# A change to a kernel

A Trainium2 kernel in Tile. Each change is traced through the code before it is run; then its result is given, and at the end why.

## The inputs

From the reference program:

~~~python
D_MODEL = 1024
BATCH = 1
SEQ = 1024
DEPTH = 2
EPS = 1e-6
MEM_LEN = 256
N_BRANCH = 4
A_WIDTH = 256
A_GROUPS = 4
A_GROUP_DIM = A_WIDTH // A_GROUPS
A_CHUNK = 128
B_HEADS = 8
B_NOPE = 64
B_ROPE = 32
B_QK_DIM = B_NOPE + B_ROPE
B_VDIM = 64
B_Q_RANK = 768
B_KV_RANK = 256
B_WIDTH = B_HEADS * B_VDIM
ATTN_BLOCK = 128
ROPE_THETA = 10000.0
C_WIDTH = 256
C_GROUP = 16
C_GROUPS = C_WIDTH // C_GROUP
C_STATE = 64
M_HEADS = 4
M_HEAD_DIM = 64
M_WIDTH = M_HEADS * M_HEAD_DIM
IN_SIZES = (A_WIDTH, A_WIDTH, A_WIDTH,
            B_Q_RANK, B_KV_RANK, B_ROPE, B_WIDTH,
            C_WIDTH, C_WIDTH,
            M_WIDTH, M_WIDTH,
            N_BRANCH * D_MODEL)
IN_WIDTH = sum(IN_SIZES)
kernel_name = "hybrid_gated_gmlp_mla_s5_memxattn"
~~~

The reference program's inputs, by name, type and shape:

~~~text
x: float32 [1, 1024, 1024]
mem: float32 [1, 256, 1024]
positions: int32 [1, 1024]
norm_g: float32 [2, 1024]
w_in: float32 [2, 1024, 7456]
b_merge: float32 [2, 4096]
a_norm_g: float32 [2, 256]
a_w_s: float32 [2, 4, 128, 128]
a_b_s: float32 [2, 4, 128]
b_q_norm_g: float32 [2, 768]
b_kv_norm_g: float32 [2, 256]
b_w_uq: float32 [2, 768, 768]
b_w_ukv: float32 [2, 256, 1024]
b_qk_g_q: float32 [2, 96]
b_qk_g_k: float32 [2, 96]
c_a_re: float32 [2, 16, 64]
c_a_im: float32 [2, 16, 64]
c_log_dt: float32 [2, 16]
c_b_re: float32 [2, 16, 64, 16]
c_b_im: float32 [2, 16, 64, 16]
c_c_re: float32 [2, 16, 16, 64]
c_c_im: float32 [2, 16, 16, 64]
c_d: float32 [2, 256]
c_w_glu: float32 [2, 256, 256]
c_b_glu: float32 [2, 256]
m_norm_g: float32 [2, 1024]
m_w_kv: float32 [2, 1024, 512]
m_qk_g_q: float32 [2, 64]
m_qk_g_k: float32 [2, 64]
w_br_a: float32 [2, 256, 1024]
w_br_b: float32 [2, 512, 1024]
w_br_c: float32 [2, 256, 1024]
w_br_m: float32 [2, 256, 1024]
w_out: float32 [2, 1024, 1024]
~~~

## The kernel

This version passes the check below. Parts that the changes do not touch are left out, as marked.

~~~python
import math
from contextlib import ExitStack
import concourse.bass as bass
import concourse.tile as tile
from concourse import mybir
from concourse.masks import make_identity
F32 = mybir.dt.float32
F32R = mybir.dt.float32r
BF16 = mybir.dt.bfloat16
I32 = mybir.dt.int32
AF = mybir.ActivationFunctionType
ALU = mybir.AluOpType
AX = mybir.AxisListType
MUL, ADD, SUB = ALU.mult, ALU.add, ALU.subtract
P = 128
D = 1024
S = 1024
EPS = 1e-6
NEG = -1.0e30
TWO_PI = 2.0 * math.pi
C1 = 6.28125
C2 = 1.9350051879882812e-3
C3 = TWO_PI - C1 - C2
MAGIC = 12582912.0
GELU_C = math.sqrt(2.0 / math.pi)
GELU_A = 0.044715
QK_SCALE = 96.0 ** -0.5
M_SCALE = 64.0 ** -0.5
B_CKV, B_CQ, B_CIN, B_BG, B_MG, B_CG, B_AU, B_AG, B_MQ, B_MRG = 0, 2, 8, 10, 14, 16, 18, 20, 22, 24
BR_KT = (2, 4, 2, 2)
BR_OFF = (0, 2, 6, 8)
CONSTS = (("norm_g", 8), ("b_merge", 32), ("gq_norm", 6), ("gkv_norm", 2), ("b_glu", 2), ("gm_norm", 8), ("gmq", 1), ("gmk", 1),
          ("b_s", 4), ("c_d", 16), ("c_a_re", 8), ("c_a_im", 8), ("c_log_dt", 8), ("gq_nope", 1), ("gk_nope", 1),
          ("gq_x1", 1), ("gq_x2", 1), ("gk_rope", 32))
class Trunk:
    def __init__(self, ctx, tc, a, out, depth):
        self.tc, self.nc, self.a, self.out, self.L = tc, tc.nc, a, out, depth
        mk = lambda **k: ctx.enter_context(tc.tile_pool(**k))
# ... lines 39 to 48 left out
        self.nid = 0
    def _n(self, base):
        self.nid += 1
        return f"{base}_{self.nid}"
    def U(self, base="u", dt=F32):
        n = self._n(base)
        return self.up.tile([P, 1024], dt, tag="u", name=n)
    def C(self, shape, base, dt=F32):
        n = self._n(base)
        return self.cp.tile(shape, dt, tag=n, name=n)
    def ss(self, n, base="s"):
        assert n <= 64
        t = self.sp.tile([P, 64], F32, tag="ss", name=self._n(base))
        return t[:, :n]
    def mm(self):
        return self.pmm.tile([P, 1024], F32, tag="mm", name=self._n("mm"))
    def tr(self):
        return self.ptr.tile([P, 512], F32, tag="tr", name=self._n("tr"))
    def pv(self):
        return self.ppv.tile([P, 512], F32, tag="pv", name=self._n("pv")) if self.ppv else self.tr()
    def psum(self, ctx, first):
        mk = lambda n, b: ctx.enter_context(self.tc.tile_pool(name=n, bufs=b, space=bass.MemoryType.PSUM))
        self.pbg = mk("pbg", 2 if first else 1)
        self.ppv = None if first else mk("ppv", 1)
    def tt(self, out, x, y, op, eng=None):
        (eng or self.nc.vector).tensor_tensor(out=out, in0=x, in1=y, op=op)
    def ts(self, out, x, s1, op0, s2=None, op1=None, eng=None):
        kw = {} if op1 is None else {"op1": op1}
        (eng or self.nc.vector).tensor_scalar(out=out, in0=x, scalar1=s1, scalar2=s2, op0=op0, **kw)
    def stt(self, out, x, s, y, op0, op1):
        self.nc.vector.scalar_tensor_tensor(out=out, in0=x, scalar=s, in1=y, op0=op0, op1=op1)
    def act(self, out, x, f, **k):
        self.nc.scalar.activation(out, x, f, **k)
    def split(self, hi, lo, src, gain=None, sub_eng=None):
        if gain is None:
            self.act(hi, src, AF.Copy)
            self.tt(lo, src, hi.bitcast(F32), SUB, eng=sub_eng)
        elif isinstance(gain, float):
            self.act(hi, src, AF.Copy, scale=gain)
            self.stt(lo, src, gain, hi.bitcast(F32), MUL, SUB)
        else:
            self.act(hi, src, AF.Identity, scale=gain)
            self.stt(lo, src, gain, hi.bitcast(F32), MUL, SUB)
    def rsqrt(self, x, n):
        y, h, t = self.ss(n, "ry"), self.ss(n, "rh"), self.ss(n, "rt")
        self.ts(y.bitcast(I32), x.bitcast(I32), 1, ALU.arith_shift_right)
        self.ts(y.bitcast(I32), y.bitcast(I32), -1, MUL, 0x5F3759DF, ADD)
        self.ts(h, x, -0.5, MUL)
        for _ in range(3):
            self.tt(t, y, y, MUL)
            self.tt(t, t, h, MUL)
            self.stt(y, t, 1.5, y, ADD, MUL)
        return y
    def sincos(self, sin, cos, x, n, tmp):
        k, r, b = tmp
        self.ts(k, x, 1.0 / TWO_PI, MUL, MAGIC, ADD)
        self.ts(k, k, MAGIC, SUB)
        self.stt(r, k, -C1, x, MUL, ADD)
        self.stt(r, k, -C2, r, MUL, ADD)
        self.stt(r, k, -C3, r, MUL, ADD)
        self.ts(r, r, math.pi, ALU.min, -math.pi, ALU.max)
        self.act(sin, r, AF.Sin)
        self.stt(b, r, -1.0, r, MUL, ALU.max)
        self.act(cos, b, AF.Sin, scale=-1.0, bias=self.half_pi)
    def wsplit(self, ap, n, gains=None, keep=False, bg=False, raw=None, eng=None):
        raw = (self.wraw(bg) if raw is None else raw)[:, :n]
        self.nc.sync.dma_start(out=raw, in_=ap)
        hi, lo = (self.U("wkh", F32R), self.U("wkl", F32R)) if keep else self.wpair(bg)
        if gains is None:
            self.nc.vector.tensor_copy(hi[:, :n], raw)
            self.tt(lo[:, :n], raw, hi[:, :n].bitcast(F32), SUB, eng=eng or self.nc.gpsimd)
        else:
            m = n // len(gains)
            for k, g in enumerate(gains):
                sl = slice(k * m, (k + 1) * m)
                self.split(hi[:, sl], lo[:, sl], raw[:, sl], gain=g)
        return hi, lo
    def spread(self, out, rows):
        for k in range(2):
            self.nc.sync.dma_start(out=out[k * 64:k * 64 + 64], in_=rows[k:k + 1].to_broadcast([64, S]))
    def wraw(self, bg=False):
        if bg:
            return self.bp.tile([P, 1024], F32, tag="br", bufs=1, name=self._n("br"))
        return self.wp.tile([P, 1024], F32, tag="wr", name=self._n("wr"))
    def wpair(self, bg=False):
        pool, x = (self.bp, "b") if bg else (self.wp, "w")
        return [pool.tile([P, 1024], F32R, tag=x + t, name=self._n(x + t)) for t in "hl"]
    def mmr(self, out, lhsT, rhs, start, stop):
        self.nc.tensor.matmul(out, lhsT, rhs, start=start, stop=stop)
    def block(self, w, xs, nkt):
        ps = self.mm()
        self.block_into(ps, w, 0, xs, nkt)
        return ps
    def block_into(self, ps, w, woff, xs, nkt, kts=None):
        hi, lo = w
        for kt in kts or range(nkt):
            sl = slice(woff + kt * P, woff + (kt + 1) * P)
            xh, xl = xs[kt]
            for j, (wa, xa) in enumerate(((hi, xh), (hi, xl), (lo, xh))):
                for h in range(2):
                    self.mmr(ps[:, h * 512:(h + 1) * 512], wa[:, sl], xa[:, h * 512:(h + 1) * 512],
                             kt == 0 and j == 0, kt == nkt - 1 and j == 2)
    def half_block(self, ps, w, xs, hs):
        hi, lo = w
        for kt in range(8):
            sl = slice(kt * P, (kt + 1) * P)
            xh, xl = xs[kt]
            self.mmr(ps, hi[:, sl], xh[:, hs], kt == 0, False)
            self.mmr(ps, hi[:, sl], xl[:, hs], False, False)
            self.mmr(ps, lo[:, sl], xh[:, hs], False, kt == 7)
    def cm(self, l, bi, xs):
        return self.block(self.wsplit(self.a["w_cm"][l, bi], 1024), xs, 8)
    def load_consts(self):
        a, L = self.a, self.L
        n = a["consts"].shape[1]
        pk = self.C([P, n], "consts")
        self.nc.sync.dma_start(out=pk, in_=a["consts"])
        at = 0
        for name, w in CONSTS:
            setattr(self, name, pk[:, at:at + w * L])
            at += w * L
        self.invf = pk[:, at:at + 16]
        self.invf_col = pk[:, at + 16:at + 17]
    def setup(self):
        nc, a, L = self.nc, self.a, self.L
        C = self.C
        self.ident = C([P, P], "ident")
        make_identity(nc, self.ident)
        self.identb = C([P, P], "identb", BF16)
        make_identity(nc, self.identb)
        self.ones = C([P, 1], "ones")
        nc.vector.memset(self.ones, 1.0)
        self.onesr = C([P, P], "onesr", F32R)
        nc.vector.tensor_copy(self.onesr, self.ones.to_broadcast([P, P]))
        self.zerob = C([P, P], "zerob", BF16)
        nc.gpsimd.memset(self.zerob, 0.0)
        self.maskb = C([P, P], "maskb", BF16)
        nc.gpsimd.memset(self.maskb, 0.0)
        nc.gpsimd.affine_select(out=self.maskb, in_=self.maskb, pattern=[[-1, P]], compare_op=ALU.is_ge,
                                fill=NEG, base=0, channel_multiplier=1)
        self.half_pi = C([P, 1], "hpi")
        nc.gpsimd.memset(self.half_pi, math.pi / 2)
        cols = self.U("cols")
        nc.gpsimd.memset(cols[:, 0:36], 0.0)
        self.sel2 = C([P, 2], "sel2")
        for sel, n, w in ((cols[:, 6:8], 2, 64),):
            nc.gpsimd.memset(sel, 1.0)
            nc.gpsimd.affine_select(out=sel, in_=sel, pattern=[[-w, n]], compare_op=ALU.is_ge, fill=0.0,
                                    base=0, channel_multiplier=1)
            nc.gpsimd.affine_select(out=sel, in_=sel, pattern=[[w, n]], compare_op=ALU.is_ge, fill=0.0,
                                    base=w - 1, channel_multiplier=-1)
        nc.vector.reduce_sum(out=cols[:, 16:24], in_=self.ident.rearrange("p (f h) -> p h f", f=16), axis=AX.X)
        nc.gpsimd.memset(cols[:, 34:35], 1.0)
        nc.vector.tensor_copy(self.sel2, cols[:, 6:8])
        self.selr = C([P, 36], "selr", F32R)
        nc.vector.tensor_copy(self.selr, cols[:, 0:36])
        self.cscr = self.dp.tile([256, 8, P], F32, name="cscr")
        self.yscr = self.dp.tile([256, 8, P], F32, name="yscr")
        self.gscr = self.dp.tile([2, P, S], F32, name="gscr")
        self.qscr = self.dp.tile([2, P, S], F32, name="qscr")
        self.xscr = self.dp.tile([8, P, S], F32, name="xscr")
        self.kscr = self.dp.tile([96, 8, S], F32, name="kscr")
        self.vscr = self.dp.tile([8, P, 8, 64], F32, name="vscr")
        self.q2scr = self.dp.tile([96, 8, S], F32, name="q2scr")
        self.rkscr = self.dp.tile([64, P], F32, name="rkscr")
        self.tabscr = self.dp.tile([2, P, S], F32, name="tabscr")
        self.ybscr = self.dp.tile([4, P, S], F32, name="ybscr")
        self.bgscr = self.dp.tile([len(BG), P, S], F32, name="bgscr")
        self.ysscr = self.dp.tile([8, P, S], F32, name="ysscr")
        self.riscr = self.dp.tile([6, 16, P], F32, name="riscr")
        self.ymscr = self.dp.tile([2, P, S], F32, name="ymscr")
    def setup_tables(self):
        nc, a, L = self.nc, self.a, self.L
        C = self.C
# ... lines 223 to 227 left out
        self.shscr = self.dp.tile([P, S], F32, name="shscr")
# ... lines 229 to 301 left out
    def make_xg(self, l, c, xt):
        hi, lo = self.U(f"xh{c}", F32R), self.U(f"xl{c}", F32R)
        self.split(hi, lo, xt, gain=self.norm_g[:, l * 8 + c:l * 8 + c + 1])
        if c == 0:
            self.xacc = self.wraw(True)
            self.xg = []
            if l == 0:
                self.tt(self.xacc, xt, xt, MUL, eng=self.nc.gpsimd)
            else:
                self.act(self.xacc, xt, AF.Square)
        else:
            sq = self.U("xsq")
            self.act(sq, xt, AF.Square)
            self.tt(self.xacc, self.xacc, sq, ADD, eng=self.nc.gpsimd)
        self.xg.append((hi, lo))
    def tok_sums(self, acc, nt=8):
        ps = self.pv()
        for t in range(nt):
            self.nc.tensor.matmul(ps[:, t:t + 1], acc[:, t * P:(t + 1) * P], self.ones, start=True, stop=True)
        return ps[:, :nt]
    def inv_rms(self, sums, n, width, pre=None):
        m = self.ss(n, "ms")
        if pre is None:
            self.ts(m, sums, 1.0 / width, MUL, EPS, ADD)
            return self.rsqrt(m, n)
        q = self.ss(n, "q")
        self.tt(q, pre, pre, MUL)
        self.tt(m, sums, q, MUL)
        self.ts(m, m, 1.0 / width, MUL, EPS, ADD)
        r = self.rsqrt(m, n)
        self.tt(r, r, pre, MUL)
        return r
    def keep(self, src, n, base):
        t = self.lp.tile([P, n], F32, tag=base, name=self._n(base))
        self.nc.vector.tensor_copy(t, src)
        return t
    def x_stats(self):
        self.rs = self.keep(self.inv_rms(self.tok_sums(self.xacc), 8, D), 8, "rs")
    def x_rows(self):
        hi, lo = self.U("dgh", F32R), self.U("dgl", F32R)
        v = lambda x: x.rearrange("p (t j) -> p t j", t=8)
        wide = lambda x: x.unsqueeze(2).to_broadcast([P, 8, P])
        ident = self.ident.unsqueeze(1).to_broadcast([P, 8, P])
        rh = self.ss(8, "rsh").bitcast(F32R)
        rl = self.ss(8, "rsl")
        nc = self.nc
        nc.vector.tensor_copy(rh, self.rs)
        self.tt(rl, self.rs, rh.bitcast(F32), SUB)
        self.tt(v(hi), ident, wide(rh.bitcast(F32)), MUL)
        self.tt(v(lo), ident, wide(rl), MUL)
        ps = self.mm()
        for h in range(2):
            hs = slice(h * 512, (h + 1) * 512)
            self.mmr(ps[:, hs], self.onesr, hi[:, hs], True, False)
            self.mmr(ps[:, hs], self.onesr, lo[:, hs], False, True)
        self.rsb = self.U("rsb")
        self.act(self.rsb, ps, AF.Copy)
    def s5_small(self, l):
        nc, a = self.nc, self.a
# ... lines 361 to 386 left out
    def s5_tables(self, l, q):
# ... lines 388 to 409 left out
        cst = hv(self.U("cst"))
# ... lines 411 to 417 left out
        ps = self.pv()
# ... lines 419 to 422 left out
        G = gs[:, q * 128:(q + 1) * 128]
        self.act(G, ps[:, 0:128], AF.Copy)
        mst, shift = self.U("mst"), self.U("shift")
# ... lines 426 to 433 left out
        ph = hv(self.U("ph"))
# ... lines 435 to 463 left out
    def s5_input(self, l):
        w = self.wcin if l == 0 else [self.wsplit(self.a["w_cm"][l, B_CIN + b], 1024) for b in range(2)]
        ps = [self.mm() for _ in range(2)]
        for kt in range(8):
            for b in range(2):
                self.block_into(ps[b], w[b], 0, self.xg, 8, (kt,))
        res = []
        for b in range(2):
            cr = self.U("cr")
            self.act(cr, ps[b], AF.Copy)
            res.append(cr)
        return res
    def s5_spread(self, cin):
        for b, cr in enumerate(cin):
            ct = self.U("ct")
            self.tt(ct.rearrange("p (s j) -> p j s", s=8), cr.rearrange("p (j s) -> p j s", s=8),
                    self.rsb.rearrange("p (j s) -> p j s", s=8), MUL)
            self.nc.sync.dma_start(out=self.cscr[b * P:(b + 1) * P].rearrange("c s j -> c (s j)"), in_=ct)
    def s5_scan(self, l, q, tabs):
        nc = self.nc
        cst, wst, mst, (c, s) = tabs
        su = self.U("su")
        U8 = su.rearrange("p (g j) -> p g j", g=8)
        nc.sync.dma_start(out=su, in_=self.cscr.rearrange("(g c) s j -> c s g j", c=16)[:, :, q * 8:q * 8 + 8, :])
        hv = lambda z: (z[:, 0:512], z[:, 512:1024])
        ps = self.mm()
# ... lines 490 to 502 left out
        self.tt(a2, a2, a1, SUB)
        for p4 in range(4):
            pr = 4 * q + p4
            sl = slice(p4 * P, (p4 + 1) * P)
            r = self.r8[:, l * 8 + pr:l * 8 + pr + 1].to_broadcast([P, P])
            nc.vector.tensor_tensor_scan(out=a1[:, sl], data0=r, data1=a0[:, sl], initial=0.0, op0=MUL, op1=ADD)
            nc.vector.tensor_tensor_scan(out=a3[:, sl], data0=r, data1=a2[:, sl], initial=0.0, op0=MUL, op1=ADD)
        xr, xi = hv(self.U("sx"))
        self.tt(a0, a1, c, MUL)
        self.tt(a2, a3, s, MUL)
        self.tt(xr, a0, a2, SUB)
        self.tt(a0, a1, s, MUL)
        self.tt(a2, a3, c, MUL)
        self.tt(xi, a0, a2, ADD)
        y = self.U("sy")
        for q4 in range(2):
            ps = self.tr()
            for k in range(4):
                g8 = q4 * 4 + k
                g = q * 8 + g8
                p4, ph = g8 // 2, slice((g % 2) * 64, (g % 2) * 64 + 64)
                o = ps[:, k * P:(k + 1) * P]
                nc.tensor.matmul(o, mst[:, g8 * P:(g8 + 1) * P], U8[:, g8, :], start=True, stop=False)
                nc.tensor.matmul(o[:, 1:P], cst[0][ph, p4 * P:(p4 + 1) * P], xr[ph, p4 * P:p4 * P + 127], start=False, stop=False)
                nc.tensor.matmul(o[:, 1:P], cst[1][ph, p4 * P:(p4 + 1) * P], xi[ph, p4 * P:p4 * P + 127], start=False, stop=True)
                self.stt(y[:, g8 * P:(g8 + 1) * P], U8[:, g8, :], self.c_d[:, l * 16 + g:l * 16 + g + 1], o, MUL, ADD)
        nc.sync.dma_start(out=self.yscr.rearrange("(g c) s j -> c s g j", c=16)[:, :, q * 8:q * 8 + 8, :], in_=y)
    def s5_glu(self, l):
        nc = self.nc
        yg, ys = [], []
        for b in range(2):
            y, tmp = self.U("yc"), self.U("gct")
            nc.sync.dma_start(out=y, in_=self.yscr[b * P:(b + 1) * P].rearrange("c s j -> c (s j)"))
            self.gelu2(y, y, tmp)
            hi, lo = self.U("gch", F32R), self.U("gcl", F32R)
            self.split(hi, lo, y, gain=0.5)
            yg.append((hi, lo))
            ys.append(y)
        w = self.wsplit(self.a["c_w_glu"][l], 512)
        for b in range(2):
            ps = self.mm()
            self.block_into(ps, w, b * 256, yg, 2)
            sg = self.U("glu")
            self.act(sg, ps, AF.Tanh, scale=0.5, bias=self.bg_half[:, l * 2 + b:l * 2 + b + 1])
            self.stt(sg, sg, 1.0, ys[b], ADD, MUL)
            nc.sync.dma_start(out=self.gscr[b], in_=sg)
    def mem_kv(self, l):
        nc, a = self.nc, self.a
        mh, ml, msum = [], [], []
        mrd = self.U("mrd")
        for h in range(2):
# ... lines 554 to 556 left out
            self.split(hi, lo, raw)
            sq = self.U("msq")
            self.act(sq, raw, AF.Square)
            rd = mrd[:, h * 256:(h + 1) * 256]
            nc.vector.reduce_sum(out=rd, in_=sq.rearrange("p (b m) -> p m b", b=4), axis=AX.X)
            mh.append(hi)
            ml.append(lo)
            msum.append(rd)
        self.tt(msum[0], msum[0], msum[1], ADD)
        rsm = self.keep(self.inv_rms(self.tok_sums(msum[0], 2), 2, D), 2, "rsm")
        ps = self.mm()
        for c in range(4):
            gains = [self.gm_norm[:, l * 8 + 2 * c + k:l * 8 + 2 * c + k + 1] for k in range(2)]
            wh, wl = self.wsplit(a["m_w_kv"][l, c], 1024, gains)
            for k in range(2):
                kt = 2 * c + k
                for j, (xa, wa) in enumerate(((mh, wh), (ml, wh), (mh, wl))):
                    for mt in range(2):
                        self.mmr(ps[:, mt * 512:(mt + 1) * 512],
                                 xa[kt // 4][:, (kt % 4) * 256 + mt * P:(kt % 4) * 256 + (mt + 1) * P],
                                 wa[:, k * 512:(k + 1) * 512], kt == 0 and j == 0, kt == 7 and j == 2)
        pv = ps.rearrange("p (t w) -> p t w", t=2)
        sq = self.U("ksq")
        sqv = sq[:, 0:512].rearrange("p (t w) -> p t w", t=2)
        self.act(sqv, pv[:, :, 0:256], AF.Square)
        ssk = self.ss(8, "ssk")
        nc.vector.reduce_sum(out=ssk.rearrange("p (t h) -> p t h", t=2),
                             in_=sqv.rearrange("p t (h d) -> p t h d", h=4), axis=AX.X)
        pre = self.ss(8, "pre")
# ... lines 586 to 603 left out
        nc.gpsimd.memset(kl[64:128].bitcast(F32), 0.0)
        for hh in range(2):
            hs = slice(hh * 64, hh * 64 + 64)
            src = pst[hs].rearrange("p (q m) -> p q m", q=2)
            d = lambda t, r: t[r].rearrange("p (q h m) -> p h q m", q=2, h=2)[:, hh]
            for r in (slice(0, 64), slice(64, 128)):
                self.act(d(k2, r), src, AF.Identity, scale=g[hs])
            self.stt(d(kl, slice(0, 64)), src, g[hs], d(k2, slice(0, 64)).bitcast(F32), MUL, SUB)
    def mq_stage(self, l):
        nc = self.nc
        ssm, sqs = self.ss(32, "ssm"), []
        for p in range(2):
            ps = self.cm(l, B_MQ + p, self.xg)
            sq = self.U("mqsq")
            self.act(sq, ps, AF.Square)
            q = self.U("mq")
            self.ts(q, ps, self.gmq[:, l:l + 1], MUL)
            nc.sync.dma_start(out=self.qscr[p], in_=q)
            sqs.append(sq)
        for p in range(2):
            nc.vector.tensor_copy(ssm.rearrange("p (t h) -> p t h", t=8)[:, :, 2 * p:2 * p + 2], self.head_sums(sqs[p], self.sel2, 2))
        pre = self.ss(32, "pre")
        nc.vector.tensor_copy(pre.rearrange("p (t h) -> p t h", t=8), self.rs.unsqueeze(2).to_broadcast([P, 8, 4]))
        r = self.inv_rms(ssm, 32, 64, pre)
        self.mqs = self.lp.tile([P, 32], F32, tag="mqs", name=self._n("mqs"))
        self.ts(self.mqs, r, M_SCALE, MUL)
    def krope(self, l):
# ... lines 631 to 637 left out
        ps = self.mm()
        for kt in range(8):
            xh, xl = self.xg[kt]
            for h in range(2):
                hs = slice(h * 512, (h + 1) * 512)
                if kt:
                    self.mmr(ps[0:32, hs], w[:, kt, 0], xl[:, hs], False, False)
# ... lines 645 to 649 left out
        pt = self.tr()
# ... lines 651 to 658 left out
        self.sspe = self.lp.tile([P, 8], F32, tag="sspe", name=self._n("sspe"))
        nc.vector.reduce_sum(out=self.sspe, in_=k2, axis=AX.X)
        self.krot = self.lp.tile([P, 8, 32], F32, tag="krot", name=self._n("krot"))
# ... lines 662 to 666 left out
    def rope_key_tables(self, l):
        rt = self.U("rt")[:, 0:512].rearrange("p (n t a f) -> p n t a f", n=2, t=8, a=2)
        g = self.gk_rope[:, l * 32:(l + 1) * 32]
        res = []
        for k, tab in enumerate((self.cos, self.sin)):
            for h in range(2):
                self.tt(rt[:, k, :, h, :], tab.rearrange("p (t f) -> p t f", t=8),
                        g[:, h * 16:h * 16 + 16].unsqueeze(1).to_broadcast([P, 8, 16]), MUL)
            res.append(rt[:, k].rearrange("p t a f -> p t (a f)"))
        return res
    def rope_query_setup(self):
        nc = self.nc
        c, s = self.U("ropec"), self.U("ropes")
        pos, x = self.U("pos", I32), self.U("ang")
        nc.sync.dma_start(out=pos, in_=self.a["pos_b"])
        nc.vector.tensor_copy(x, pos)
        self.ts(x, x, self.invf_col, MUL)
        self.sincos(s, c, x, S, [self.U("rk"), self.U("rr"), self.U("rb")])
        for k, t in enumerate((c, s)):
            nc.sync.dma_start(out=self.tabscr[k], in_=t)
    def rope_query_tables(self):
        res = []
        for k in range(2):
            t = self.U("ropet")
            self.nc.sync.dma_start(out=t, in_=self.tabscr[k])
            res.append(t)
        return res
    def latents(self, l, first, n, base, gain, between=()):
        res = []
        for b in range(n):
            ps = self.cm(l, first + b, self.xg)
            if b < len(between):
                for f in between[b]:
                    f()
            hi, lo = self.U(f"{base}h{b}", F32R), self.U(f"{base}l{b}", F32R)
            if b == 0:
                acc = self.U(base + "acc")
                self.act(acc, ps, AF.Square)
            else:
                sq = self.U(base + "sq")
                self.act(sq, ps, AF.Square)
                self.tt(acc, acc, sq, ADD, eng=self.nc.gpsimd)
            self.split(hi, lo, ps, gain=gain[:, l * n + b:l * n + b + 1])
            res.append((hi, lo))
        return res, acc
    def head_sums(self, sq, sel, n):
        ps = self.pv()
        for t in range(8):
            self.nc.tensor.matmul(ps[:, t * n:(t + 1) * n], sq[:, t * P:(t + 1) * P], sel, start=True, stop=True)
        return ps[:, 0:8 * n].rearrange("p (t h) -> p t h", t=8)
    def q_stage(self, l, qacc):
        nc = self.nc
        c, s = self.rope_query_tables()
        w = lambda b: self.wsplit(self.a["b_w_uq"][l, b], 768)
        g = [t[:, l:l + 1] for t in (self.gq_x1, self.gq_x2)]
        dst = self.q2scr
# ... lines 723 to 725 left out
        t1, o2 = s, c
        self.stt(o1, ps1, g[0], c, MUL, MUL)
        self.stt(t2, ps1, g[0], s, MUL, MUL)
        self.stt(t1, ps2, g[1], s, MUL, MUL)
        self.stt(o2, ps2, g[1], c, MUL, MUL)
        self.tt(o1, o1, t1, SUB, eng=nc.gpsimd)
        self.tt(o2, o2, t2, ADD, eng=nc.gpsimd)
        sq1, sq2 = self.U("qsq"), self.U("qsq")
        self.act(sq1, ps1, AF.Square)
        self.act(sq2, ps2, AF.Square)
        self.tt(sq1, sq1, sq2, ADD)
        for x, o in enumerate((o1, o2)):
            nc.sync.dma_start(out=dst[64 + 16 * x:80 + 16 * x].rearrange("f h s -> (f h) s"), in_=o)
        rows = [self.tr() for _ in range(2)]
        def sums(sq, at, first=False, last=False):
            hi, lo = self.U("sqh", F32R), self.U("sql", F32R)
            self.split(hi, lo, sq)
            for k, part in enumerate((hi, lo)):
                for h in range(2):
                    self.mmr(rows[h][0:10], self.selr[:, at:at + 10], part[:, h * 512:(h + 1) * 512], first and k == 0, last and k == 1)
        sqs = [(sq1, 16)]
        for p in range(4):
            ps = self.block(w(2 + p), self.cq, 6)
            sq = self.U("qsq")
            self.act(sq, ps, AF.Square)
            q = self.U("q")
            self.ts(q, ps, self.gqk[:, l:l + 1], MUL)
            for hh in range(2):
                nc.sync.dma_start(out=dst[0:64, 2 * p + hh], in_=q[hh * 64:hh * 64 + 64])
            sums(*sqs[p], first=p == 0)
            if p == 1:
                sums(qacc, 26)
            sqs.append((sq, 6 - 2 * p))
        sums(*sqs[4], last=True)
        row = self.U("row")
        for h in range(2):
            self.act(row[0:10, h * 512:(h + 1) * 512], rows[h][0:10], AF.Copy)
        pt = self.mm()
        for t in range(8):
            nc.tensor.transpose(pt[:, t * 10:(t + 1) * 10], row[0:10, t * P:(t + 1) * P], self.ident[0:10, 0:10])
        pv = pt[:, 0:80].rearrange("p (t m) -> p m t", t=8)
        alq = self.inv_rms(pv[:, 8], 8, 768, self.rs)
        pre, ssq = self.ss(64, "pre"), self.ss(64, "ssq")
        v3 = lambda x: x.rearrange("p (h t) -> p h t", h=8)
        nc.vector.tensor_copy(v3(pre), alq.unsqueeze(1).to_broadcast([P, 8, 8]))
        nc.vector.tensor_copy(v3(ssq), pv[:, 0:8])
        r = self.inv_rms(ssq, 64, 96, pre)
        qs = self.lp.tile([P, 64], F32, tag="qs", name=self._n("qs"))
        self.ts(qs, r, QK_SCALE, MUL)
        nqs = self.lp.tile([P, 64], F32, tag="nqs", name=self._n("nqs"))
        self.ts(nqs, r, -QK_SCALE, MUL)
        self.qs, self.nqs = [[t[:, 16 * p:16 * p + 16] for p in range(4)] for t in (qs, nqs)]
    def v_stage(self, l):
        nc = self.nc
        wh, wl = self.wsplit(self.a["b_w_v"][l], 1024)
        for t in range(8):
            ps = self.tr()
            xsl = slice(t * P, (t + 1) * P)
            for kt in range(2):
                wsl = slice(kt * 512, (kt + 1) * 512)
                xh, xl = self.ckv[kt]
                self.mmr(ps, xh[:, xsl], wh[:, wsl], kt == 0, False)
# ... lines 788 to 791 left out
            nc.sync.dma_start(out=self.vscr[:, :, t, :].rearrange("h p d -> p h d"), in_=vt[:, 0:512].rearrange("p (h d) -> p h d", h=8))
    def k_stage(self, l, between):
        nc = self.nc
        w = self.wsplit(self.a["b_w_k"][l], 1024)
        kraw, sqs = [], []
        ssk = self.lp.tile([P, 64], F32, tag="ss64", name=self._n("ssk"))
        def sums(p):
            nc.vector.tensor_copy(ssk[:, p * 16:(p + 1) * 16].rearrange("p (h t) -> p t h", h=2),
                                  self.head_sums(sqs[p], self.sel2, 2))
        for p in range(4):
            ps = self.mm()
            self.block_into(ps, w, p * 256, self.ckv, 2)
            sq = self.U("ksq")
            self.act(sq, ps, AF.Square)
            sqs.append(sq)
            kr = self.U("kraw")
            self.act(kr, ps, AF.Copy)
            kraw.append(kr)
            if p:
                sums(p - 1)
        between()
        sums(3)
        v3 = lambda x: x.rearrange("p (h t) -> p h t", h=8)
        b8 = self.bkv.unsqueeze(1).to_broadcast([P, 8, 8])
        bb = self.ss(64, "bb")
        self.tt(v3(bb), b8, b8, MUL)
        self.tt(ssk, ssk, bb, MUL)
        self.tt(v3(ssk), v3(ssk), self.sspe.unsqueeze(1).to_broadcast([P, 8, 8]), ADD)
        self.ts(ssk, ssk, 1.0 / 96.0, MUL, EPS, ADD)
        rk = self.keep(self.rsqrt(ssk, 64), 64, "qs")
        fk = self.ss(64, "fk")
        self.tt(v3(fk), v3(rk), b8, MUL)
        pt = self.tr()
        nc.tensor.transpose(pt[0:64, 0:P], fk, self.ident)
        fr = self.U("fkr")[0:64, 0:P]
        nc.vector.tensor_copy(fr, pt[0:64, 0:P])
        nc.sync.dma_start(out=self.rkscr, in_=fr)
        rows = self.rkscr.rearrange("(h t) j -> h (t j)", h=8)
        rbs = []
        for p in range(4):
# ... lines 832 to 851 left out
    def fetch(self, src, pair=None, raw=None, sub_eng=None):
        n = src.shape[0]
        raw = self.wraw() if raw is None else raw
        self.nc.sync.dma_start(out=raw[0:n], in_=src)
        hi, lo = pair or (self.U("fh", F32R), self.U("fl", F32R))
        self.split(hi[0:n], lo[0:n], raw[0:n], sub_eng=sub_eng or self.nc.gpsimd)
        return hi, lo
    def load_head(self, h):
        k = self.fetch(self.kscr[:, h])
        raw, v = self.wraw(), self.U("v", F32R)
        raw = raw[:, 0:512]
        self.nc.sync.dma_start(out=raw, in_=self.vscr[h].rearrange("p t d -> p (t d)"))
        vv = v.rearrange("p (t k d) -> p k t d", t=8, k=2)
        self.split(vv[:, 0], vv[:, 1], raw.rearrange("p (t d) -> p t d", t=8), sub_eng=self.nc.gpsimd)
        return k, v
    def load_q(self, h):
        return self.fetch(self.q2scr[:, h], self.wpair())
# ... lines 869 to 872 left out
        res = []
# ... lines 874 to 892 left out
    def attn_probs(self, scores):
        pts = []
        for ps, n, nm, sc, sm in scores:
            pr = self.U("pr")
            self.act(pr[:, 0:n], ps[:, 0:n], AF.Exp, bias=nm, scale=sc, accum_out=sm)
            pts.append(pr)
        return pts
    def sum_rows(self, sums, dst):
        nc = self.nc
        ri = self.ss(16, "ri")
        nc.vector.reciprocal(out=ri, in_=sums)
        pt = self.tr()
        nc.tensor.transpose(pt[0:16, 0:P], ri, self.ident)
        rows = self.U("rows")
        nc.vector.tensor_copy(rows[0:16, 0:P], pt[0:16, 0:P])
        nc.sync.dma_start(out=dst, in_=rows[0:16, 0:P])
    def attn_values(self, hh, b, pts, v, y, mid):
        nc = self.nc
        if b % 2 == 0:
            self.acc = self.pv()
        o = self.acc[:, (b % 2) * 256:(b % 2 + 1) * 256]
        def turn(s2):
            pt = self.tr()
            for sj in range(2):
                st = 2 * s2 + sj
                for j in range(2):
                    d = pt[:, sj * 256 + j * P:sj * 256 + (j + 1) * P]
                    if st > 2 * b + j:
                        self.mmr(d, self.zerob, self.identb, True, True)
                    else:
                        nc.tensor.transpose(d, pts[j][:, st * P:(st + 1) * P], self.ident)
            pu = self.U("pT", F32R)
            self.split(pu[:, 0:512], pu[:, 512:1024], pt)
            return pu
        def add(s2, pu):
            for sj in range(2):
                st = 2 * s2 + sj
                vs = v[:, st * P:(st + 1) * P]
                ph, pl = pu[:, sj * 256:sj * 256 + 256], pu[:, 512 + sj * 256:512 + sj * 256 + 256]
                self.mmr(o, vs, ph, st == 0, False)
                self.mmr(o, vs, pl, False, st == 2 * b + 1)
# ... lines 934 to 945 left out
    def fold(self, y, o, hh):
        a, b = slice(hh * 64, hh * 64 + 64), slice(64 - hh * 64, 128 - hh * 64)
        tmp = self.yp.tile([P, 512], F32, tag="yt", name=self._n("yt"))
        self.act(tmp[a], o[b], AF.Copy)
        self.tt(y[a], o[a], tmp[a], ADD)
    def mem_q(self, head):
        nc = self.nc
        raw, q = self.wraw(), self.U("mq", F32R)
        hs = slice(head % 2 * 64, head % 2 * 64 + 64)
        for k in range(2):
            nc.sync.dma_start(out=raw[k * 64:k * 64 + 64], in_=self.qscr[head // 2, hs])
        self.act(q, raw, AF.Copy)
        self.tt(q[64:128], raw[64:128], q[64:128].bitcast(F32), SUB)
        return q
# ... lines 960 to 963 left out
        ps = self.mm()
# ... lines 965 to 974 left out
    def mem_probs(self, scores, sm):
        ps, nm, sc = scores
        pr = self.U("mpr")
        for j in range(4):
            self.act(pr[:, j * 256:(j + 1) * 256], ps[:, j * 256:(j + 1) * 256], AF.Exp,
                     bias=nm[:, j:j + 1], scale=sc[:, j:j + 1], accum_out=sm[:, j:j + 1])
        return pr
# ... lines 982 to 997 left out
    def mem_attention(self, l):
        steps = [(h, c) for h in range(4) for c in range(2)]
        qts = {}
        msum = self.lp.tile([P, 64], F32, tag="ss64", name=self._n("msum"))
        sums = [msum[:, 16 * p:16 * p + 16] for p in range(2)]
        def front(i):
            h, c = steps[i]
            at = h % 2 * 8 + 4 * c
            return self.mem_probs(self.mem_scores(h, c, qts[h]), sums[h // 2][:, at:at + 4])
# ... lines 1007 to 1020 left out
    def attention(self, l):
        steps = [(h, b) for h in range(8) for b in range(4)]
        kv, qts, ys = {}, {}, {}
        sums = self.lp.tile([P, 64], F32, tag="ss64", name=self._n("asum"))
        def load(i):
            if i >= len(steps):
                return
            h, b = steps[i]
            if b == 0:
                qts[h] = self.load_q(h)
                kv[h] = self.load_head(h)
        def scores(i):
            h, b = steps[i]
            self.asum = sums[:, h // 2 * 16:h // 2 * 16 + 16]
            return self.attn_scores(h, b, qts[h], kv[h][0])
# ... lines 1036 to 1044 left out
            def mid():
                if nxt is not None:
                    box.append(self.attn_probs(nxt))
# ... lines 1048 to 1053 left out
    def cmn(self, l, bi):
        t = self.U("cmn")
        self.tt(t, self.cm(l, bi, self.xg), self.rsb, MUL)
        return t
    def background(self, l, bi, bias=None, y=None, ri=None, dst=None):
        nc = self.nc
        ft = lambda n, dt=F32: self.fp.tile([P, S], dt, tag="ft", name=self._n(n))
# ... lines 1061 to 1064 left out
        for h in range(2):
            hs = slice(h * 512, (h + 1) * 512)
            with low():
                ps = self.pbg.tile([P, 512], F32, tag="bg", name=self._n("bg"))
# ... lines 1069 to 1089 left out
    def bg_gate(self, l, br, b):
        bi = {1: B_BG, 2: B_CG, 3: B_MG}[br] + b
        y = {1: self.ybscr, 2: self.gscr, 3: self.ymscr}[br][b]
        ri = {1: 0, 2: 0, 3: 4}[br] + b
        self.background(l, bi, y=y, ri=self.riscr[ri], dst=self.ysscr[BR_OFF[br] - 2 + b])
    def bg_merge(self, l, i, c):
        at = l * 32 + 8 * i + c
        self.background(l, B_MRG + 8 * i + c, bias=self.bm_half[:, at:at + 1], dst=self.bgscr[BG.index((i, c))])
    def gated(self, br, own):
        ys = []
        for b in range(BR_KT[br]):
            pair = None
            if b < min(own, 2):
                pair = self.wpair(True)
            elif b < own:
                pair = [self.fp.tile([P, S], F32R, tag="ft", name=self._n("ys")) if 2 * b + k < 7 else self.U("ys", F32R)
                        for k in range(2)]
            ys.append(self.fetch(self.ysscr[BR_OFF[br] - 2 + b], pair, self.wraw(True), self.nc.vector))
        return ys
    def silu2(self, l, bi):
        x = self.cmn(l, bi)
        sg = self.U("sg")
        self.act(sg, x, AF.Tanh, scale=0.5)
        self.stt(sg, sg, 1.0, x, ADD, MUL)
        return sg
    def gelu2(self, out, x, tmp):
        self.act(tmp, x, AF.Square)
        self.ts(tmp, tmp, GELU_A, MUL, 1.0, ADD)
        self.tt(tmp, tmp, x, MUL)
        self.act(tmp, tmp, AF.Tanh, scale=GELU_C)
        self.stt(out, tmp, 1.0, x, ADD, MUL)
# ... lines 1121 to 1199 left out
        per = 8 // kt
# ... lines 1201 to 1204 left out
        res = None
        def weights(c):
            off = (BR_OFF[i] * 8 + c * kt) * P
            return self.wsplit(self.a["w_br"][l][:, off:off + 1024], 1024, keep=True, raw=self.wraw(last),
                               eng=nc.vector if first and c == 0 else None)
# ... lines 1210 to 1244 left out
        xs = [self.U("x") for _ in range(8)]
# ... lines 1246 to 1269 left out
            def scan(q):
                self.s5_scan(l, q, st[q])
            def glu():
                self.s5_glu(l)
# ... lines 1274 to 1320 left out
NU = 38
AH = (6, 4, 3)
NBW = 2
LOW = 100000
BG = [(1, c) for c in range(8)] + [(3, c) for c in range(6, 8)]
NB1 = 9
NB2 = 10
def trunk_kernel(tc, a, out, depth=2):
    with ExitStack() as ctx:
        t = Trunk(ctx, tc, a, out, depth)
        t.lp = ctx.enter_context(tc.tile_pool(name="lp", bufs=1))
        t.run()
def _layout(i):
    import numpy as np
    f = {k: np.asarray(v) for k, v in i.items()}
    L = f["w_in"].shape[0]
    A = np.ascontiguousarray
# ... lines 1338 to 1346 left out
    def pcol(v, n):
        return A(v.reshape(L, n, P).transpose(2, 0, 1).reshape(P, L * n))
# ... lines 1349 to 1354 left out
    r["gmq"] = A(np.tile(f["m_qk_g_q"].T, (2, 1)))
    r["gmk"] = A(np.tile(f["m_qk_g_k"].T, (2, 1)))
    r["b_s"] = A(f["a_b_s"].transpose(2, 0, 1).reshape(P, L * 4))
    r["c_d"] = A(np.repeat(f["c_d"].reshape(L, 16, 16).transpose(2, 0, 1).reshape(16, L * 16), 8, axis=0))
    r["gq_nope"] = np.tile(f["b_qk_g_q"][:, :64].T, (2, 1))
    r["gk_nope"] = np.tile(f["b_qk_g_k"][:, :64].T, (2, 1))
# ... lines 1361 to 1363 left out
    def st(v):
        return A(v.reshape(L, 8, 2, 64).transpose(2, 3, 0, 1).reshape(P, L * 8))
# ... lines 1366 to 1369 left out
    def stb(v):
        return v.reshape(L, 8, 2, 64, 16).transpose(0, 2, 3, 1, 4).reshape(L, P, 128)
# ... lines 1372 to 1375 left out
    at = 0
# ... lines 1377 to 1380 left out
    def kmaj(v, kt):
        return A(v.reshape(L, kt, P, -1).transpose(0, 2, 1, 3).reshape(L, P, -1))
    def blocks(v, kt, n):
        return A(v.reshape(L, kt, P, -1, n).transpose(0, 3, 2, 1, 4).reshape(L, -1, P, kt * n))
# ... lines 1385 to 1407 left out
def kernel(**inputs):
# ... lines 1409 to 1414 left out
    for name, v in arrs.items():
        arrays[f"in_{name}_dram"] = v
        aps[name] = nc.dram_tensor(f"in_{name}_dram", v.shape, mybir.dt.from_np(v.dtype), kind="ExternalInput").ap()
    out = nc.dram_tensor("out_0_dram", (8, P, S), F32, kind="ExternalOutput").ap()
    with tile.TileContext(nc) as tc:
        trunk_kernel(tc, aps, out)
    res = run_bass_kernel_spmd(nc, [arrays], core_ids=[0])
# ... lines 1422 to 1424 left out
~~~

## The check

Each version is built for the chip and then run in the instruction-level simulator with its race detector on. The run must end, and the outputs must be finite and agree with the reference within bounds. A version can fail by a data race, a semaphore race, a deadlock, NaN or inf, wrong values, a read of memory that it has not written, or a refusal by the build. The simulator fills memory that was never written with NaN and refuses most reads of bytes that still belong to an earlier tile. Tile gives a tile its slot at its first write; tiles of one tag take their slots in the order in which the code first writes them, while other ready work may be reordered; a deadlock over slots is found when the kernel is built.

## Change 1, to the kernel above

~~~diff
--- before.py
+++ after.py
@@ -190,7 +190,9 @@
         nc.gpsimd.memset(self.half_pi, math.pi / 2)
         cols = self.U("cols")
         nc.gpsimd.memset(cols[:, 0:36], 0.0)
-        self.sel2 = C([P, 2], "sel2")
+        self.sel2, self.one1 = C([P, 32], "sel2"), C([P, 32], "one1")
+        nc.gpsimd.memset(self.one1, 0.0)
+        nc.gpsimd.memset(self.one1[:, 0:1], 1.0)
         for sel, n, w in ((cols[:, 6:8], 2, 64),):
             nc.gpsimd.memset(sel, 1.0)
             nc.gpsimd.affine_select(out=sel, in_=sel, pattern=[[-w, n]], compare_op=ALU.is_ge, fill=0.0,
@@ -199,7 +201,8 @@
                                     base=w - 1, channel_multiplier=-1)
         nc.vector.reduce_sum(out=cols[:, 16:24], in_=self.ident.rearrange("p (f h) -> p h f", f=16), axis=AX.X)
         nc.gpsimd.memset(cols[:, 34:35], 1.0)
-        nc.vector.tensor_copy(self.sel2, cols[:, 6:8])
+        nc.vector.memset(self.sel2, 0.0)
+        nc.vector.tensor_copy(self.sel2[:, 0:2], cols[:, 6:8])
         self.selr = C([P, 36], "selr", F32R)
         nc.vector.tensor_copy(self.selr, cols[:, 0:36])
         self.cscr = self.dp.tile([256, 8, P], F32, name="cscr")
@@ -314,11 +317,32 @@
             self.act(sq, xt, AF.Square)
             self.tt(self.xacc, self.xacc, sq, ADD, eng=self.nc.gpsimd)
         self.xg.append((hi, lo))
-    def tok_sums(self, acc, nt=8):
+    def quad(self, parts):
         ps = self.pv()
-        for t in range(nt):
-            self.nc.tensor.matmul(ps[:, t:t + 1], acc[:, t * P:(t + 1) * P], self.ones, start=True, stop=True)
-        return ps[:, :nt]
+        w = parts[0][0][1].shape[1]
+        for j in range(len(parts[0])):
+            for i, part in enumerate(parts):
+                sel, x = part[j]
+                self.nc.tensor.matmul(ps[32 * i:32 * i + 32, 0:w], sel, x, start=j == 0, stop=j == len(part) - 1)
+        rows = self.U("srow")
+        self.act(rows[:, 0:w], ps[:, 0:w], AF.Copy)
+        return rows[:, 0:w]
+    def turn(self, rows):
+        pt = self.tr()
+        n = rows.shape[1] // P
+        for k in range(n):
+            self.nc.tensor.transpose(pt[:, k * P:(k + 1) * P], rows[:, k * P:(k + 1) * P], self.ident)
+        return pt[:, 0:n * P].rearrange("p (t r) -> p t r", t=n)
+    def tok_sums(self, accs, nt=8):
+        if nt < 4:
+            ps = self.pv()
+            for t in range(nt):
+                self.nc.tensor.matmul(ps[:, t:t + 1], accs[0][:, t * P:(t + 1) * P], self.ones, start=True, stop=True)
+            return ps[:, :nt]
+        v = self.turn(self.quad([[(self.one1, x[:, i * 256:(i + 1) * 256]) for x in accs] for i in range(4)]))
+        res = self.ss(8, "toks")
+        self.nc.vector.tensor_copy(res.rearrange("p (i k) -> p k i", k=2), v[:, :, 0:128:32])
+        return res
     def inv_rms(self, sums, n, width, pre=None):
         m = self.ss(n, "ms")
         if pre is None:
@@ -336,7 +360,7 @@
         self.nc.vector.tensor_copy(t, src)
         return t
     def x_stats(self):
-        self.rs = self.keep(self.inv_rms(self.tok_sums(self.xacc), 8, D), 8, "rs")
+        self.rs = self.keep(self.inv_rms(self.tok_sums([self.xacc]), 8, D), 8, "rs")
     def x_rows(self):
         hi, lo = self.U("dgh", F32R), self.U("dgl", F32R)
         v = lambda x: x.rearrange("p (t j) -> p t j", t=8)
@@ -515,17 +539,18 @@
         self.tt(a2, a3, c, MUL)
         self.tt(xi, a0, a2, ADD)
         y = self.U("sy")
-        for q4 in range(2):
-            ps = self.tr()
-            for k in range(4):
-                g8 = q4 * 4 + k
-                g = q * 8 + g8
-                p4, ph = g8 // 2, slice((g % 2) * 64, (g % 2) * 64 + 64)
-                o = ps[:, k * P:(k + 1) * P]
-                nc.tensor.matmul(o, mst[:, g8 * P:(g8 + 1) * P], U8[:, g8, :], start=True, stop=False)
-                nc.tensor.matmul(o[:, 1:P], cst[0][ph, p4 * P:(p4 + 1) * P], xr[ph, p4 * P:p4 * P + 127], start=False, stop=False)
-                nc.tensor.matmul(o[:, 1:P], cst[1][ph, p4 * P:(p4 + 1) * P], xi[ph, p4 * P:p4 * P + 127], start=False, stop=True)
-                self.stt(y[:, g8 * P:(g8 + 1) * P], U8[:, g8, :], self.c_d[:, l * 16 + g:l * 16 + g + 1], o, MUL, ADD)
+        ps = [self.tr() for _ in range(2)]
+        for g8 in range(8):
+            nc.tensor.matmul(ps[g8 % 2][:, g8 // 2 * P:(g8 // 2 + 1) * P], mst[:, g8 * P:(g8 + 1) * P], U8[:, g8, :],
+                             start=g8 < 2, stop=False)
+        for x, (z, xs) in enumerate(((cst[0], xr), (cst[1], xi))):
+            for g8 in range(8):
+                p4, ph = g8 // 2, slice(g8 % 2 * 64, g8 % 2 * 64 + 64)
+                nc.tensor.matmul(ps[g8 % 2][:, p4 * P + 1:(p4 + 1) * P], z[ph, p4 * P:(p4 + 1) * P], xs[ph, p4 * P:p4 * P + 127],
+                                 start=False, stop=x == 1 and g8 > 5)
+        for g8 in range(8):
+            self.stt(y[:, g8 * P:(g8 + 1) * P], U8[:, g8, :], self.c_d[:, l * 16 + q * 8 + g8:l * 16 + q * 8 + g8 + 1],
+                     ps[g8 % 2][:, g8 // 2 * P:(g8 // 2 + 1) * P], MUL, ADD)
         nc.sync.dma_start(out=self.yscr.rearrange("(g c) s j -> c s g j", c=16)[:, :, q * 8:q * 8 + 8, :], in_=y)
     def s5_glu(self, l):
         nc = self.nc
@@ -563,7 +588,7 @@
             ml.append(lo)
             msum.append(rd)
         self.tt(msum[0], msum[0], msum[1], ADD)
-        rsm = self.keep(self.inv_rms(self.tok_sums(msum[0], 2), 2, D), 2, "rsm")
+        rsm = self.keep(self.inv_rms(self.tok_sums([msum[0]], 2), 2, D), 2, "rsm")
         ps = self.mm()
         for c in range(4):
             gains = [self.gm_norm[:, l * 8 + 2 * c + k:l * 8 + 2 * c + k + 1] for k in range(2)]
@@ -620,8 +645,9 @@
             self.ts(q, ps, self.gmq[:, l:l + 1], MUL)
             nc.sync.dma_start(out=self.qscr[p], in_=q)
             sqs.append(sq)
-        for p in range(2):
-            nc.vector.tensor_copy(ssm.rearrange("p (t h) -> p t h", t=8)[:, :, 2 * p:2 * p + 2], self.head_sums(sqs[p], self.sel2, 2))
+        v = self.turn(self.quad([[(self.sel2, sqs[i % 2][:, i // 2 * 512:i // 2 * 512 + 512])] for i in range(4)]))
+        for i in range(4):
+            nc.vector.tensor_copy(ssm.rearrange("p (u t h) -> p u t h", u=2, t=4)[:, i // 2, :, 2 * (i % 2):2 * (i % 2) + 2], v[:, :, 32 * i:32 * i + 2])
         pre = self.ss(32, "pre")
         nc.vector.tensor_copy(pre.rearrange("p (t h) -> p t h", t=8), self.rs.unsqueeze(2).to_broadcast([P, 8, 4]))
         r = self.inv_rms(ssm, 32, 64, pre)
@@ -692,28 +718,22 @@
             res.append(t)
         return res
     def latents(self, l, first, n, base, gain, between=()):
-        res = []
+        res, acc = [], []
         for b in range(n):
             ps = self.cm(l, first + b, self.xg)
             if b < len(between):
                 for f in between[b]:
                     f()
             hi, lo = self.U(f"{base}h{b}", F32R), self.U(f"{base}l{b}", F32R)
-            if b == 0:
-                acc = self.U(base + "acc")
-                self.act(acc, ps, AF.Square)
+            sq = self.U(base + "sq")
+            self.act(sq, ps, AF.Square)
+            if b == 0 or n == 2:
+                acc.append(sq)
             else:
-                sq = self.U(base + "sq")
-                self.act(sq, ps, AF.Square)
-                self.tt(acc, acc, sq, ADD, eng=self.nc.gpsimd)
+                self.tt(acc[0], acc[0], sq, ADD, eng=self.nc.gpsimd)
             self.split(hi, lo, ps, gain=gain[:, l * n + b:l * n + b + 1])
             res.append((hi, lo))
         return res, acc
-    def head_sums(self, sq, sel, n):
-        ps = self.pv()
-        for t in range(8):
-            self.nc.tensor.matmul(ps[:, t * n:(t + 1) * n], sq[:, t * P:(t + 1) * P], sel, start=True, stop=True)
-        return ps[:, 0:8 * n].rearrange("p (t h) -> p t h", t=8)
     def q_stage(self, l, qacc):
         nc = self.nc
         c, s = self.rope_query_tables()
@@ -754,7 +774,7 @@
                 nc.sync.dma_start(out=dst[0:64, 2 * p + hh], in_=q[hh * 64:hh * 64 + 64])
             sums(*sqs[p], first=p == 0)
             if p == 1:
-                sums(qacc, 26)
+                sums(qacc[0], 26)
             sqs.append((sq, 6 - 2 * p))
         sums(*sqs[4], last=True)
         row = self.U("row")
@@ -795,9 +815,6 @@
         w = self.wsplit(self.a["b_w_k"][l], 1024)
         kraw, sqs = [], []
         ssk = self.lp.tile([P, 64], F32, tag="ss64", name=self._n("ssk"))
-        def sums(p):
-            nc.vector.tensor_copy(ssk[:, p * 16:(p + 1) * 16].rearrange("p (h t) -> p t h", h=2),
-                                  self.head_sums(sqs[p], self.sel2, 2))
         for p in range(4):
             ps = self.mm()
             self.block_into(ps, w, p * 256, self.ckv, 2)
@@ -807,10 +824,11 @@
             kr = self.U("kraw")
             self.act(kr, ps, AF.Copy)
             kraw.append(kr)
-            if p:
-                sums(p - 1)
         between()
-        sums(3)
+        for h in range(2):
+            v = self.turn(self.quad([[(self.sel2, sq[:, h * 512:(h + 1) * 512])] for sq in sqs]))
+            for hh in range(2):
+                nc.vector.tensor_copy(ssk.rearrange("p (q a t) -> p a t q", q=4, a=2)[:, hh, 4 * h:4 * h + 4], v[:, :, hh:128:32])
         v3 = lambda x: x.rearrange("p (h t) -> p h t", h=8)
         b8 = self.bkv.unsqueeze(1).to_broadcast([P, 8, 8])
         bb = self.ss(64, "bb")
~~~

### Trace

1. The hunks, in order.
- setup: `sel2` grows from [128,2] to [128,32]; new `one1` [128,32] fp32, two gpsimd memsets.
- setup: `sel2` is zeroed on VectorE, then columns 0:2 are copied from `cols[:, 6:8]`.
- New `quad` (four 32-partition matmul outputs in one `pv()` tile, ScalarE copy to a "u" tile) and `turn` (transposes into a `tr()` tile); `tok_sums` takes a list.
- `x_stats`, `mem_kv`: the argument is wrapped in a list.
- `s5_scan`: two "tr" tiles live together; groups go to bank `g8 % 2`; start and stop flags change.
- `mq_stage`: `head_sums` replaced by `quad` and `turn`, four copies into `ssm`.
- `latents`: `acc` becomes a list; for n == 2 it holds two squares; `head_sums` removed.
- `q_stage`: `qacc[0]`.
- `k_stage`: sums move after `between()`, two `quad` and `turn` rounds into `ssk`.

2. Constants. `one1` is fully written by `memset(self.one1, 0.0)`, then column 0 set to 1. `sel2` is fully written by its memset before the copy. Tile orders the overlapping writes to one tile. Growth is 128 + 120 bytes nominal per partition; pool sizes are in lines left out, so no total is formed.

3. `quad` operands. lhsT `sel` is [128,32] fp32 and `x` is [128,w] fp32, so the output is [32,w] at partitions 0, 32, 64, 96. With w = 256 or 512 it fits the 512-column bank. Is partition 96 a legal start? The Trainium skill, "TensorE: Matmul & The Clock Gate", gives tile positions 0/32/64/96, with the output's start partition as the column tile. The same page notes a hardware bug for quadrant 3 in the `xbus_sel` table, a field that page places on LDW/MM for trn1, and it reports a measured 4×4 packing. The stated rule allows 96; a small build risk stays.

4. `quad` flags. For `tok_sums` with two accs: j=0 issues i=0..3 with start, j=1 issues i=0..3 without. Does the start at i=1 clear the bits of i=0? The Trainium skill, "PSUM — Partial Sum Buffer", limits the zero region to the bank times the quadrants written, and says groups in different quadrants are independent. Each i owns one quadrant, so j=1 adds. All four use 128 contraction rows, so they are column tiles of one row tile, which may share a bank. All 128 partitions × w columns are written before `self.act(rows[:, 0:w], ps[:, 0:w], AF.Copy)`; rows other than the selected ones are zeros from zero columns of `sel`.

5. `turn`. `rows[:, k*P:(k+1)*P]` is [128,128] fp32 SBUF; n = 2 or 4, at most 512 columns. Each transpose overwrites its own columns and nothing accumulates. `v[p, k, r] = rows[r, k*128+p]`.

6. `tok_sums` indices, nt=8. Row 32i holds the sums of tokens i*256 + c. So `v[p,k,32i]` is token i*256 + k*128 + p, tile t = 2i + k. `res` viewed as "p (i k) -> p k i" with k=2 places [k,i] at column 2i + k: i=0,k=1 gives 1; i=2,k=0 gives 4; i=3,k=1 gives 7. Shapes are [128,2,4] on both sides. `mem_kv` has nt=2 and takes the old path on `accs[0]`.

7. `latents`. n=6 (`gq_norm` width 6): b=0 appends, b=1..5 add into `acc[0]`, and `sums(qacc[0], 26)` reads it. n=2: both squares go to `quad`, where PSUM adds them (step 4). The caller that passes the ckv list to `tok_sums` is in `run`, left out; the printed signature matches a list. Removed: one gpsimd add and its waits, replaced by the PE read of the second square, which Tile tracks.

8. `mq_stage`. Part i takes `sqs[i % 2]`, token half i//2. Rows 32i, 32i+1 are heads 2(i%2), 2(i%2)+1. `v[p,k,32i+hh]` is token (i//2)*512 + k*128 + p. The destination index is u*16 + t*4 + h = (4u+t)*4 + h, the old "(t h)" layout. i=0: u=0, h 0:2; i=1: u=0, h 2:4; i=3: u=1, h 2:4. All 32 columns are written, each copy [128,4,2].

9. `k_stage`. Part i = p; row 32p + hh is head 2p + hh. `v[:, :, hh:128:32]` is [128, 4 tiles, 4 pairs]; for hh=1 it picks 1, 33, 65, 97. Destination "(q a t) -> a t q" indexed `[hh, 4h:4h+4]` is [128,4,4] at column q*16 + hh*8 + t, the old `p*16 + h*8 + t`. h=0,1 and hh=0,1 cover all 64 columns.

10. `s5_scan` first loop. g8=0 writes ps[0] columns 0:128 with start; g8=1 does the same on ps[1]. `mst` slices are 128 wide, so the start clears the bank on all four quadrants. g8=2 writes ps[0] columns 128:256 without start: bits clear, overwrite. g8=4 takes 256:384, g8=6 takes 384:512; g8=7 takes 384:512 of ps[1]. This is the idiom on the PSUM page: start on the first matmul in the bank only, disjoint columns. The TensorE page states matmuls start and end in program order, so g8=0 and 1 come first if issue order holds; g8=2 does not overlap g8=0 in bytes, but the code puts it later on the same tile and engine. If the scheduler issued g8=2 before g8=0, its bits would be cleared and the later adds would overwrite. All read the same `mst` and `su` tiles; g8=0 and g8=2 write one bank of one tile, where Tile gives two TensorE instructions queue order.

11. Second loop. x=0, g8=0 adds into ps[0] columns 1:128, bits set by the first loop. g8=5 adds into ps[1] columns 257:384 with rows 64:128. The old `g % 2` equals `g8 % 2` since q*8 is even. Even groups (rows 0:64) all go to ps[0], odd groups (rows 64:128) to ps[1], so the two 64-row tiles running side by side never share a bank. The stop falls at x=1, g8=6 and 7, the last matmul of each bank. Missing stops on other column ranges change nothing in hardware by the PSUM page's account of `last_mm`.

12. Evacuation. `stt` for g8 reads ps[g8%2] at block g8//2, `c_d` column l*16 + q*8 + g8, equal to the old l*16 + g. One PSUM input only. All reads follow every matmul in program order, and Tile serialises same-bank pairs of engines.

13. Slots. `s5_scan` needs two "tr" slots at once. `q_stage` already holds `rows = [self.tr() for _ in range(2)]` live together, so the pool has at least two. In `quad` plus `turn`, the `pv()` tile is released by the ScalarE copy before `turn` needs a slot, so even when `pv()` falls back to `tr()` one free slot is enough. In `k_stage` all four `sqs` now stay live with four `kraw` across `between()`, about three more "u" tiles, plus `srow`; the ckv list adds one more. NU = 38; the peak depends on `run` and `between`, left out, so a slot deadlock is possible but not shown.

14. Weighing. No printed line yields a certain fault. The riskiest new access is the accumulation without start in `s5_scan`, closed by `start=g8 < 2` with disjoint columns per bank. Next are the matmul at partition 96 and the "u" slot pressure, both build-time risks. The forecast is a pass.

Verdict before the run: it passes the check (chance of passing: 66 in 100).

### Result

The version passed the check.

## Why change 1 passed

A near version failed with a data race:

~~~text
PsumBankConflict: PSUM bank conflict (core 0): PE WRITE(tr_249_1672) and the earlier PE WRITE(tr_249_1672) both use PSUM bank 4, partitions 0-31, and nothing orders them: the earlier instruction is PE instruction #532 and engine PE is only synchronized with PE instructions through #497. PSUM collision: two Tensor Engine matmuls from different row tiles (stationary operands at SBUF partitions 0 and 64, tiling mode 64x128) write the same PSUM bank quadrant (partitions 0-127 and 0-127) without ordering. The PE array runs different row tiles of one tiling mode concurrently; on trn2 this is NRT error 1004 (PSUM_COLLISION) at 4 or more fp32 columns per matmul and silently wrong sums at 1-2 columns [cut]
~~~

From that version to this one:

~~~diff
--- before.py
+++ after.py
@@ -540,19 +540,16 @@
         self.tt(xi, a0, a2, ADD)
         y = self.U("sy")
-        for q4 in range(2):
-            ps = self.tr()
-            for k in range(4):
-                g8 = q4 * 4 + k
-                nc.tensor.matmul(ps[:, k * P:(k + 1) * P], mst[:, g8 * P:(g8 + 1) * P], U8[:, g8, :], start=k == 0, stop=False)
-            for x, (z, xs) in enumerate(((cst[0], xr), (cst[1], xi))):
-                for k in range(4):
-                    p4, ph = (q4 * 4 + k) // 2, slice(k % 2 * 64, k % 2 * 64 + 64)
-                    nc.tensor.matmul(ps[:, k * P + 1:(k + 1) * P], z[ph, p4 * P:(p4 + 1) * P], xs[ph, p4 * P:p4 * P + 127],
-                                     start=False, stop=x == 1 and k == 3)
-            for k in range(4):
-                g8 = q4 * 4 + k
-                g = q * 8 + g8
-                o = ps[:, k * P:(k + 1) * P]
-                self.stt(y[:, g8 * P:(g8 + 1) * P], U8[:, g8, :], self.c_d[:, l * 16 + g:l * 16 + g + 1], o, MUL, ADD)
+        ps = [self.tr() for _ in range(2)]
+        for g8 in range(8):
+            nc.tensor.matmul(ps[g8 % 2][:, g8 // 2 * P:(g8 // 2 + 1) * P], mst[:, g8 * P:(g8 + 1) * P], U8[:, g8, :],
+                             start=g8 < 2, stop=False)
+        for x, (z, xs) in enumerate(((cst[0], xr), (cst[1], xi))):
+            for g8 in range(8):
+                p4, ph = g8 // 2, slice(g8 % 2 * 64, g8 % 2 * 64 + 64)
+                nc.tensor.matmul(ps[g8 % 2][:, p4 * P + 1:(p4 + 1) * P], z[ph, p4 * P:(p4 + 1) * P], xs[ph, p4 * P:p4 * P + 127],
+                                 start=False, stop=x == 1 and g8 > 5)
+        for g8 in range(8):
+            self.stt(y[:, g8 * P:(g8 + 1) * P], U8[:, g8, :], self.c_d[:, l * 16 + q * 8 + g8:l * 16 + q * 8 + g8 + 1],
+                     ps[g8 % 2][:, g8 // 2 * P:(g8 // 2 + 1) * P], MUL, ADD)
         nc.sync.dma_start(out=self.yscr.rearrange("(g c) s j -> c s g j", c=16)[:, :, q * 8:q * 8 + 8, :], in_=y)
     def s5_glu(self, l):
~~~

The riskiest place is the second matmul loop of `s5_scan`. Its stationary operands `z[ph, ...]` have 64 rows and alternate between partitions 0:64 and 64:128, back to back. The Trainium skill, "PSUM — Partial Sum Buffer", states that two TensorE writes from different row tiles of one tiling mode into one bank × quadrant, with nothing to order them, collide; the message states the same rule.

The line that keeps it right is the destination `ps[g8 % 2][...]` together with `slice(g8 % 2 * 64, g8 % 2 * 64 + 64)`: rows 0:64 always write `ps[0]`, rows 64:128 always write `ps[1]`, two live tiles in separate banks.

The near version used one `ps = self.tr()` per `q4` and `slice(k % 2 * 64, k % 2 * 64 + 64)`, so k=0 and k=1 wrote one bank from partitions 0 and 64 with nothing between them. The message matches: `tr_249_1672`, bank 4, "partitions 0 and 64, tiling mode 64x128". It quotes no source lines; the pair is likely k=0 and k=1.

The original kernel also put both row tiles in one bank. There the `stt` read of `o` stood between groups, which likely ordered them through Tile's same-bank serialising. The near version moved those reads after all matmuls of the same `q4`.

`start=g8 < 2` with four disjoint 128-column blocks per bank keeps the sums right. A chip run: not run.

The trace in hindsight. Step 11 decided it: even groups go to `ps[0]`, odd groups to `ps[1]`, so the row tiles never share a bank. Step 14 ranked the missing start flags as riskiest and omitted this hazard, the one the near version hit.

Steps 2, 7 and 13 rested on left-out lines (pool sizes, `run`, `between`); "about three more" in step 13 was an estimate. Step 10 relied on g8=0 being issued before g8=2.

The result settles, for the build and the simulator only: the output at partition 96 is accepted, the "u" and "tr" slots suffice, the ckv list reaches a compatible caller, and the issue order of step 10 held.

To carry over. When a change regroups matmuls whose stationary operands start at different partitions (0 and 64), check that each row tile writes its own PSUM tile. Check also whether a read by another engine, moved out of the loop, was what stood between them.
